# A change to a kernel

A Trainium2 kernel in raw Bass. Each change is traced through the code before it is run; then its result is given, and at the end why.

## The inputs

From the reference program:

~~~python
D_MODEL = 1024
BATCH = 1
SEQ = 1024
DEPTH = 1
N_MIXERS = 4
EPS = 1e-6
CONV_WIDTH = 31
HGRN_EXPAND = 128
HGRN_HEADS = D_MODEL // HGRN_EXPAND
HGRN_CHUNK = 64
POOL_WINDOWS = (2, 4, 8, 16)
POOL_GROUPS = len(POOL_WINDOWS)
POOL_DIM = D_MODEL // POOL_GROUPS
SB_HEADS = 16
SB_HEAD_DIM = D_MODEL // SB_HEADS
SB_BLOCK = 128
MOE_GROUPS = 4
MOE_EXPERTS_PER_GROUP = 8
MOE_EXPERTS = MOE_GROUPS * MOE_EXPERTS_PER_GROUP
MOE_TOP_K = 2
MOE_HIDDEN = D_MODEL // 2
MOE_BLOCK = 128
ATT_HEADS = 8
ATT_KV_HEADS = 2
ATT_HEAD_DIM = 128
ATT_GROUP = ATT_HEADS // ATT_KV_HEADS
ROPE_THETA = 500000.0
ROPE_FRACTION = 4
IDX_HEADS = 4
IDX_DIM = 64
TOPK_MAX = 256
Q_BLOCK = 128
SSM_EXPAND = 2
SSM_D_INNER = SSM_EXPAND * D_MODEL
SSM_HEAD_DIM = 64
SSM_HEADS = SSM_D_INNER // SSM_HEAD_DIM
SSM_GROUPS = 4
SSM_STATE = 128
SSM_CONV = 4
SSM_CHUNK = 128
N_BRANCHES = 2
ATT_Q_DIM = ATT_HEADS * ATT_HEAD_DIM
ATT_KV_DIM = ATT_KV_HEADS * ATT_HEAD_DIM
IDX_ROT_DIM = IDX_DIM // ROPE_FRACTION
def setup_inputs(seed=0):
    out = dict(first_inputs(seed))
    for name, value in second_inputs(seed + 1).items():
        if name != "x":
            out[name + "_2"] = value
    return out
def setup_inputs(seed=0):
    import zlib
    import numpy as np
    out = dict(_drawn_inputs(seed))
    spreads = {}
    factors = {'ada_b': 2.866,
     'norm_mix_g': 4.386,
     'norm_ffn_g': 2.873,
     'conv_b_in': 8.0,
     'conv_b_dw': 7.505,
     'conv_ln_g': 4.34,
     'conv_ln_b': 8.0,
     'moe_b_rg': 8.0,
     'moe_b_re': 8.0,
     'ada_b_2': 8.0,
     'q_norm_g_2': 8.0,
     'k_norm_g_2': 8.0,
     'idx_k_ln_g_2': 8.0,
     'idx_k_ln_b_2': 154.79,
     'conv_b_2': 8.0,
     'd_skip_2': 5.383,
     'ssm_norm_g_2': 3.398}
    for name, (base, spread) in spreads.items():
        noise = np.random.default_rng([zlib.crc32(name.encode()), seed]).standard_normal(out[name].shape)
        drawn = base * np.exp(spread * noise) if base else spread * noise
        out[name] = jnp.asarray(drawn.astype(out[name].dtype))
    for name, factor in factors.items():
        out[name] = (out[name] * factor).astype(out[name].dtype)
    return out
~~~

## The kernel

This version passes the check below. Parts that the changes do not touch are left out, as marked.

~~~python
import numpy as np
from contextlib import ExitStack
import concourse.bass as bass
from concourse import mybir
F32 = mybir.dt.float32
I32 = mybir.dt.int32
U32 = mybir.dt.uint32
BF16 = mybir.dt.bfloat16
F16 = mybir.dt.float16
ALU = mybir.AluOpType
ACT = mybir.ActivationFunctionType
AX = mybir.AxisListType
P = 128
D = 1024
S = 1024
KC = D // P
TT = S // P
HALF = 512
# ... lines 19 to 73 left out
class Core:
# ... lines 75 to 80 left out
    def sem(self, name):
        self.sems.append(self.nc.alloc_semaphore(name))
        return self.sems[-1]
# ... lines 84 to 134 left out
def modulation_stage(k):
    nc, ins = k.nc, k.ins
    slots, nbanks = 3, 6
    with ExitStack() as ctx:
        ring = k.sb("ada_ring", [P, slots, KC, HALF], ctx=ctx)
        parts, mod_mm = k.sb("mod_parts", [P, 2, HALF], ctx=ctx), k.sem("mod_mm")
# ... lines 141 to 148 left out
        squared, var_ready, std_ready, rstd_ready, normed_ready, transposed, turned = (k.sem(f"mix_{n}") for n in (
            "squared", "var", "std", "rstd", "normed", "transposed", "turned"))
        taps, pair, taps_ready = k.sb("taps_up", [P, KC, TAPS_ROW], ctx=ctx), k.taps_pair, k.taps_ready
        block = ctx.enter_context(nc.Block())
        groups = [(h, c) for h in range(2) for c in range(KC)]
        @block.sync
        def _(sp):
            x = ins["x"].rearrange("(p t) d -> p t d", t=TT)
            for t in range(TT):
                sp.dma_start(k.x_tok[:, t, :], x[:, t, :]).then_inc(x_in[t], 16)
            for n, j in enumerate(FIRST_PIECES):
                if n >= slots:
                    sp.wait_ge(ada_used, n - slots + 1)
                sp.dma_start(ring[:, n % slots], modulation_source(k, j)).then_inc(ada_in[n % slots], 16)
            for i in range(2):
                load_conv_weights(k, sp, i)
        @block.gpsimd
        def _(pool):
            w_dw = k.pv("conv_w_dw", 0, KC * CONV).rearrange("p (i j) -> p i j", j=CONV)
            nc.gpsimd.memset(taps[:, :, :], 0.0).then_inc(taps_ready, 1)
            pool.wait_ge(taps_ready, 1)
            pool.wait_ge(tables_in, 32)
            for j in range(CONV):
                at = CONV + RATE - 2 - j
                nc.gpsimd.tensor_scalar(taps[:, :, at:at + 1], w_dw[:, :, j:j + 1], W_UP, None, ALU.mult) \
                    .then_inc(taps_ready, 1)
            pool.wait_ge(taps_ready, CONV + 1)
            nc.gpsimd.tensor_copy(pair[:, :, 0, :], taps[:, :, :]).then_inc(taps_ready, 1)
            pool.wait_ge(taps_ready, CONV + 2)
            nc.gpsimd.tensor_tensor(pair[:, :, 1, :], taps[:, :, :], pair[:, :, 0, :], ALU.subtract) \
                .then_inc(taps_ready, 1)
        @block.scalar
        def _(act):
# ... lines 182 to 186 left out
            for t in range(TT):
# ... lines 188 to 190 left out
                nc.scalar.activation(sq[:, t % 2], k.x_tok[:, t, :], ACT.Square,
# ... lines 192 to 195 left out
            for t in range(TT):
                nc.scalar.activation(normed[:, t, :], k.x_tok[:, t, :], ACT.Copy, scale=ss[:, t:t + 1]) \
                    .then_inc(normed_ready, 1)
            act.wait_ge(mod_done, 1)
            for g, (h, c) in enumerate(groups):
                act.wait_ge(transposed, g + 1)
                nc.scalar.activation(k.y[:, c, h * HALF:(h + 1) * HALF], banks[g % nbanks][:, :], ACT.Copy,
                                     scale=k.gain[:, c:c + 1]).then_inc(turned, 1)
        @block.vector
        def _(dve):
# ... lines 206 to 211 left out
            for n, j in enumerate(FIRST_PIECES):
                dve.wait_ge(ada_in[n % slots], 16 * (n // slots + 1))
                if n >= 2:
                    dve.wait_ge(mod_mm, n - 1)
                modulation_products(k, step, ring[:, n % slots], parts[:, n % 2, :], j).then_inc(ada_used, 1)
                if n % 2:
                    at = KC if n == 1 else 0
                    dve.wait_ge(mod_mm, n + 1)
# ... lines 220 to 224 left out
        def _(pe):
            pe.wait_ge(tables_in, 32)
            def sums(n):
                pe.wait_ge(ada_used, n + 1)
                modulation_sums(k, mod_ps, parts[:, n % 2, :], FIRST_PIECES[n]).then_inc(mod_mm, 1)
            for g, (h, c) in enumerate(groups):
# ... lines 231 to 235 left out
                if g >= nbanks:
                    pe.wait_ge(turned, g - nbanks + 1)
# ... lines 238 to 246 left out
def low_part(nc, out, w, high):
    return nc.vector.scalar_tensor_tensor(out, in0=w, scalar=W_UP, in1=high, op0=ALU.mult, op1=ALU.subtract)
# ... lines 249 to 251 left out
def conv_stage(k):
    nc, ins = k.nc, k.ins
    with ExitStack() as ctx:
        w, w_in = k.cw, k.cw_in
        sums, ada_slot = k.late_sums, k.late_slot
# ... lines 257 to 271 left out
        mm_done, sig_done, u_done, small, dve_step = (k.sem(f"c_{n}") for n in ("mm", "sig", "u", "small", "dve"))
        high, low = (k.sem(f"c_{n}") for n in ("high", "low"))
# ... lines 274 to 277 left out
        band_ready, half_done, bias_mm = (k.sem(f"c_{n}") for n in ("band_ready", "half_done", "bias_mm"))
        block = ctx.enter_context(nc.Block())
        pieces = [(h, c) for h in range(2) for c in range(KC)]
# ... lines 281 to 320 left out
        def _(pool):
            def to_channels(i):
                pool.wait_ge(y_out, i + 1)
                if i >= 2:
                    pool.wait_ge(y_in[i % 2], 16 * CG * (i // 2))
                pool.dma_start(k.y_dram[i % 2], y_sb[:, i % 2]).then_inc(y_stored, 16)
                pool.wait_ge(y_stored, 16 * (i + 1))
                for g in range(CG):
                    pool.dma_start(k.y[g * CPG:(g + 1) * CPG, i, :].rearrange("c (b n) -> c b n", b=RATE),
                                 k.y_dram[i % 2, :, g].rearrange("(b c) n -> c b n", c=CPG)).then_inc(y_in[i % 2], 16)
            for i in range(last):
                to_channels(i)
            for n in range(2):
                pool.wait_ge(y_in[n], 16 * CG * (KC // 2 - n))
        @block.tensor
        def _(pe):
# ... lines 337 to 357 left out
            def biases():
# ... lines 359 to 362 left out
                done.then_inc(bias_mm, 1)
            for i in range(KC):
                pe.wait_ge(high, i + 1)
# ... lines 366 to 379 left out
                done.then_inc(mm_done, 1)
# ... lines 381 to 389 left out
        def _(act):
            def split(i):
                act.wait_ge(w_in[i % 2], 32 * (i // 2 + 1))
                if i >= 2:
                    act.wait_ge(mm_done, i - 1)
                high_part(nc, ws[:, 0, i % 2], w[:, i % 2]).then_inc(high, 1)
# ... lines 396 to 400 left out
            for h, c in pieces:
                span = slice(h * HALF, (h + 1) * HALF)
                nc.scalar.activation(k.hT[:, 0, c, span], k.y[:, c, span], ACT.Identity, bias=shift(c)).then_inc(h_high, 1)
            for i in range(KC):
                if i + 1 < KC:
                    split(i + 1)
                act.wait_ge(mm_done, i + 1)
# ... lines 408 to 424 left out
        def _(dve):
            step = chain(dve, dve_step)
            v = nc.vector
            def split(i):
                dve.wait_ge(high, i + 1)
# ... lines 430 to 450 left out
            for n, (h, c) in enumerate(pieces):
# ... lines 452 to 461 left out
            for i in range(KC):
# ... lines 463 to 478 left out
                else:
                    dve.wait_ge(bias_mm, 1)
# ... lines 481 to 488 left out
            dve.wait_ge(y_stored, 16 * (last - 1))
            for half in range(2):
                dve.wait_ge(half_done, 2 * last + half + 1)
                g = slice(half * (CG // 2), (half + 1) * (CG // 2))
                v.scalar_tensor_tensor(y_sb[:, last % 2, g], in0=conv_ps[:, :].rearrange("p (g n) -> p g n", g=CG)[:, g],
                                       scalar=1.0 / W_UP, in1=b_ph[:, g, last].unsqueeze(2).to_broadcast([P, CG // 2, P]),
                                       op0=ALU.mult, op1=ALU.add).then_inc(y_out, 1)
def front_stage(k):
# ... lines 497 to 503 stand in the diff
        sq = cells(k, 6 * UNIT, 4 * HALF).rearrange("p (a n) -> p a n", a=4)
        gated = cells(k, 6 * UNIT + 4 * HALF, 2 * D).rearrange("p (a d) -> p a d", a=2)
        ws = arena_units(k, 4, 2).bitcast(F16).rearrange("p (a c n) -> p a c n", a=2, c=KC)
        normed = arena_units(k, 3).rearrange("p (t d) -> p t d", t=4)
        ring = [arena_units(k, n).rearrange("p (c n) -> p c n", c=KC) for n in (2, 1)]
        sums, gate = sb("sums", [P, 4, HALF]), sb("gate", [P, D])
        rstd, mean1 = sums[:, 0:2], sums[:, 2]
        ss, eps, zeros = sb("ss", [P, TT]), sb("eps", [P, 1]), gated[:, 1, :]
        wl, lws = sb("wl", [P, KC, NL]), sb("lws", [P, 2, KC, NL], F16)
        mean_ps, var_ps = k.mean_ps, k.ps("f_var", [P, HALF], ctx=ctx)
        small = k.ps("f_small", [P, HALF], ctx=ctx)
        mod_ps, bias_ps = small[:, 0:72], small[:, 72:72 + NL]
        lg_ps = small[:, 128:128 + TT * NL].rearrange("p (t n) -> p t n", t=TT)
        acc = [k.ps(f"f_acc{i}", [P, D], ctx=ctx)[:, :] for i in range(2)] + [mean_ps[:, :, :].rearrange("p a n -> p (a n)")]
        turned_ps = acc[2]
# ... lines 519 to 537 stand in the diff
        tile_hT = lambda n, t, h: k.hT[:, n, 4 * h:4 * h + 4, t * P:(t + 1) * P]
        turned_of = lambda h: turned_ps[:, h * HALF:(h + 1) * HALF].rearrange("p (c q) -> p c q", q=P)
        @block.sync
        def _(sp):
            for c in range(KC):
                sp.dma_start(w[:, c, :], ins["conv_w_out"][c * P:(c + 1) * P, :]).then_inc(w_in[c], 16)
            sp.dma_start(k.router_w[:, :, :], ins["router_w"].rearrange("(p c) n -> p c n", c=KC)).then_inc(k.router_in, 16)
            sp.dma_start(k.router_b[:, :], ins["router_b"].partition_broadcast(P)).then_inc(k.router_in, 16)
            sp.dma_start(k.router_rows[:, :], ins["rows"].partition_broadcast(P)).then_inc(k.router_in, 16)
            sp.dma_start(k.token_ids[:, :], ins["token_ids"]).then_inc(k.router_in, 16)
            sp.wait_ge(mod_mm, 1)
            sp.dma_start(k.x_tok[:, :, :], ins["x"].rearrange("(p t) d -> p t d", t=TT)).then_inc(k.x_again, 16)
            sp.wait_ge(zero_sb, 1)
            zero_fill(k, sp, zeros, zeroed)
            sp.wait_ge(low, 4)
            sp.dma_start(ring[0], modulation_source(k, pieces[0])).then_inc(ada_in[0], 16)
            sp.wait_ge(h_low, 2 * KC)
            sp.dma_start(ring[1], modulation_source(k, pieces[1])).then_inc(ada_in[1], 16)
            load_gate(k, sp, 0)
            for n in range(2, len(pieces)):
                sp.wait_ge(ada_used, n - 1)
                sp.dma_start(ring[n % 2], modulation_source(k, pieces[n])).then_inc(ada_in[n % 2], 16)
            sp.wait_ge(ada_used, len(pieces) - 1)
            load_up(k, sp, 0)
            sp.wait_ge(ada_used, len(pieces))
# ... lines 563 to 580 stand in the diff
                pe.wait_ge(squared, KC * h + c + 1)
                if h == 1 and c == 0:
                    pe.wait_ge(var_sb, 1)
                nc.tensor.matmul(var_ps[:, :], lhsT=k.const("mean_d"), rhs=sq[:, c % 4], start=c == 0,
                                 stop=c == KC - 1).then_inc(sq_used, 1)
            def products(t, c):
                for h in range(2):
                    last = product(nc, acc[acc_of[t]][:, h * HALF:(h + 1) * HALF],
# ... lines 589 to 591 left out
            def turn(t):
                pe.wait_ge(normed_ready, t + 1)
                if t == 0:
                    pe.wait_ge(gated_done, 3)
                for h in range(2):
# ... lines 597 to 602 left out
                    last.then_inc(turned, 1)
# ... lines 604 to 613 left out
            def late_sums(n):
                pe.wait_ge(ada_used, n + 1)
                modulation_sums(k, mod_ps, sums[:, n % 4, :], pieces[n]).then_inc(late_mm, 1)
# ... lines 617 to 619 left out
            for n, j in enumerate(SECOND_PIECES):
                last = modulation_sums(k, mod_ps, k.late_sums[:, n, :], j)
            last.then_inc(mod_mm, 1)
            for c in range(KC):
                variance(0, c)
            pe.wait_ge(mod_ready, 1)
# ... lines 626 to 629 left out
            last.then_inc(gate_mm, 1)
            pe.wait_ge(gate_sb, 1)
            pe.wait_ge(mean_free, 1)
            for c in range(KC):
                pe.wait_ge(high, c + 1)
# ... lines 635 to 637 left out
                for t in range(3):
                    last = products(t, c)
                    if c == KC - 1:
                        last.then_inc(mm_done, 1)
                if c:
                    variance(1, c - 1)
            variance(1, KC - 1)
# ... lines 645 to 649 left out
            last.then_inc(bias_mm, 1)
            for t in range(3, TT):
                pe.wait_ge(gated_done, held[t] + 1)
                for c in range(KC):
                    if t == 4:
                        pe.wait_ge(h_high, KC + c + 1)
                        pe.wait_ge(h_low, KC + c + 1)
                    last = products(t, c)
                last.then_inc(mm_done, 1)
                for n in turns_behind.get(t, ()):
# ... lines 660 to 669 stand in the diff
            v = nc.vector
            step = chain(dve, dve_step)
            def centre(h, c):
                v.tensor_tensor(y(h, c), y(h, c), mean1 if h else mean_ps[:, 0, :], ALU.subtract).then_inc(centred, 1)
            def weight_low(c):
                dve.wait_ge(high, c + 1)
                low_part(nc, ws[:, 1, c, :], w[:, c, :], ws[:, 0, c, :]).then_inc(low, 1)
            def variance(h):
                dve.wait_ge(sq_used, KC * (h + 1))
                v.tensor_scalar(rstd[:, h], var_ps[:, :], EPS, None, ALU.add).then_inc(var_sb, 1)
            def invert(h):
                dve.wait_ge(std_done, h + 1)
                step(v.reciprocal(rstd[:, h], rstd[:, h]))
# ... lines 683 to 688 left out
            def gate_rows(t):
                dve.wait_ge(mm_done, t + 1)
                if t == 1:
                    dve.wait_ge(zeroed, 64)
                elif t >= 2:
                    dve.wait_ge(added, t - 1)
                v.tensor_tensor(gated[:, t % 2], acc[acc_of[t]], gate[:, :], ALU.mult).then_inc(gated_done, 1)
# ... lines 696 to 698 left out
            def turned_low(t):
                for h in range(2):
                    dve.wait_ge(t_high, 2 * t + h + 1)
                    v.tensor_tensor(tile_hT(1, t, h), turned_of(h), tile_hT(0, t, h), ALU.subtract).then_inc(t_low, 1)
            def piece(n):
                dve.wait_ge(ada_in[n % 2], 16 * (n // 2 + 1))
                if n >= 4:
                    dve.wait_ge(late_mm, n - 3)
                modulation_products(k, step, ring[n % 2], sums[:, n % 4, :], pieces[n]).then_inc(ada_used, 1)
            v.memset(eps[:, :], EPS).then_inc(small_sb, 1)
            dve.wait_ge(mean_done, 1)
            for c in range(KC):
                centre(0, c)
            dve.wait_ge(mean_done, 2)
            v.tensor_copy(mean1, mean_ps[:, 1, :]).then_inc(mean_free, 1)
# ... lines 714 to 723 stand in the diff
                if c + 1 < KC:
                    scale(0, c + 1)
                hidden_low(0, c)
                if c + 2 < KC:
                    weight_low(c + 2)
                centre(1, c)
            gate_rows(0)
            variance(1)
            gate_rows(1)
            invert(1)
# ... lines 734 to 741 left out
            dve.wait_ge(k.router_in, 64)
            dve.wait_ge(k.row_gain_in, 32)
            v.tensor_tensor(wl[:, :, :], k.router_w[:, :, :],
                            k.row_gain[:, 0, :].unsqueeze(2).to_broadcast([P, KC, NL]), ALU.mult).then_inc(folded, 1)
            dve.wait_ge(bias_mm, 1)
            step(v.tensor_tensor(k.router_b[:, :], k.router_b[:, :], bias_ps, ALU.add))
            dve.wait_ge(l_high, 1)
            low_part(nc, lws[:, 1].rearrange("p c n -> p (c n)"), wl[:, :, :].rearrange("p c n -> p (c n)"),
# ... lines 750 to 762 stand in the diff
                                   in1=k.router_b[:, :].unsqueeze(1).to_broadcast([P, TT, NL]), op0=ALU.mult, op1=ALU.add)
            v.tensor_tensor(k.mod[:, 40:48], mod_ps[:, 40:48], k.pv("ada_b", 40, 8), ALU.add)
            step(v.tensor_tensor(k.mod[:, 48:72], mod_ps[:, 48:72], k.pv("ada_b_2", 0, 24), ALU.add))
            step(modulated_gain(k, 2))
        @block.scalar
        def _(act):
            def weight_high(c):
                act.wait_ge(w_in[c], 16)
                high_part(nc, ws[:, 0, c, :], w[:, c, :]).then_inc(high, 1)
# ... lines 772 to 777 left out
            def root(h):
                act.wait_ge(var_sb, h + 1)
                nc.scalar.activation(rstd[:, h], rstd[:, h], ACT.Sqrt).then_inc(std_done, 1)
# ... lines 781 to 787 left out
            def row_root(t):
                slot = normed[:, t % 4, :]
                act.wait_ge(added, t + 1)
# ... lines 791 to 793 left out
                if t >= 4:
                    act.wait_ge(k.normed_stored, 16 * t)
                    act.wait_ge(turned, 2 * (t - 3))
                nc.scalar.activation(slot, k.x_tok[:, t, :], ACT.Square, accum_out=ss[:, t:t + 1]).then_inc(row_squared, 1)
# ... lines 798 to 800 left out
            def normalise(t):
                act.wait_ge(row_rstd, t + 1)
                nc.scalar.activation(normed[:, t % 4, :].rearrange("p (c q) -> p q c", c=KC),
                                     k.x_tok[:, t, :].rearrange("p (q c) -> p q c", c=KC), ACT.Copy, scale=ss[:, t:t + 1]) \
                    .then_inc(normed_ready, 1)
                act.wait_ge(normed_ready, t + 1)
                act.dma_start(k.normed_dram[t * P:(t + 1) * P, :], normed[:, t % 4, :]).then_inc(k.normed_stored, 16)
            def turned_high(t):
# ... lines 809 to 819 stand in the diff
                act.dma_start(k.row_gain_dram[n].rearrange("(c p) -> p c", p=P), of,
                              allow_slow_non_contiguous=True).then_inc(k.row_gain_out, 16)
            for c in range(KC):
                hidden(0, c)
                if c + 2 < KC:
                    weight_high(c + 2)
                if c:
                    square(1, c - 1)
            square(1, KC - 1)
            root(1)
# ... lines 830 to 832 left out
                              allow_slow_non_contiguous=True).then_inc(k.row_gain_in, 16)
            for t in range(2):
                row_root(t)
            for c in range(KC):
                hidden(1, c)
            row_root(2)
            for t in range(3):
                normalise(t)
# ... lines 841 to 852 stand in the diff
            pool.wait_ge(k.x_again, 16)
            for t in range(TT):
# ... lines 855 to 862 stand in the diff
    with ExitStack() as ctx:
        sb = lambda n, s, d=F32: k.sb(f"r_{n}", s, d, ctx=ctx)
        lg, rows, tokid = k.logits, k.router_rows, k.token_ids
        ones16, before16 = sb("ones16", [P, P], F16), sb("before16", [P, P], F16)
        el, tmp = sb("el", [P, TT, EXPERTS]), sb("tmp", [P, TT, EXPERTS])
        oh1, oh2 = sb("oh1", [P, TT, EXPERTS]), sb("oh2", [P, TT, EXPERTS])
        mask = sb("mask", [P, TT + 1, EXPERTS], F16)
        goh, gex = sb("goh", [P, TT, GROUPS]), sb("gex", [P, TT, GROUPS])
# ... lines 871 to 873 left out
        dest_f, blk, low = sb("dest_f", [P, 2, TT]), sb("blk", [P, 2, TT]), sb("low", [P, 2, TT])
        unit, count = sb("unit", [P, TABLE_ROWS]), sb("count", [P, TABLE_ROWS])
        low_hot, blk_hot = sb("low_hot", [P, 2, TT, BLOCK], F16), sb("blk_hot", [P, 2, TT, TABLE_ROWS], F16)
        pos_ps = k.ps("r_pos_ps", [P, TT + 1, EXPERTS], ctx=ctx)
        cnt_ps = pos_ps[:, TT, :]
        tab_ps = k.ps("r_tab_ps", [BLOCK, TABLE_ROWS], ctx=ctx)
        ex_in, ex_done, e2_in, e2_done = (k.sem(f"r_{n}") for n in (
            "ex_in", "ex_done", "e2_in", "e2_done"))
        gate_ps, gate_mm = k.ps("r_gate_ps", [P, D], ctx=ctx), k.sem("r_gate_mm")
        mask_ready, pos_done, hot, tab_done, tables16, dve_step = (k.sem(f"r_{n}") for n in (
# ... lines 884 to 889 stand in the diff
                last = nc.tensor.matmul(gate_ps[:, c * P:(c + 1) * P],
                                        lhsT=k.mod[:, 5 * KC + c:5 * KC + c + 1].to_broadcast([P, P]),
                                        rhs=k.const("ident"), start=True, stop=True)
            last.then_inc(gate_mm, 1)
            pe.wait_ge(mask_ready, 1)
            pe.wait_ge(tables16, 3)
            nc.tensor.matmul(pos_ps[:, :, :], lhsT=before16[:, :], rhs=mask[:, :, :], start=True, stop=False)
            for t in range(TT):
# ... lines 898 to 908 left out
        def _(act):
            act.wait_ge(ex_in, 1)
            nc.scalar.activation(gex[:, :, :], gex[:, :, :], ACT.Exp).then_inc(ex_done, 1)
            act.wait_ge(e2_in, 1)
            nc.scalar.activation(e2[:, :], e2[:, :], ACT.Exp).then_inc(e2_done, 1)
            act.wait_ge(gate_mm, 1)
            for half in range(2):
                rows_of = slice(half * BLOCK, (half + 1) * BLOCK)
                nc.scalar.copy(k.gate_half[rows_of, :], gate_ps[rows_of, half * HALF:(half + 1) * HALF])
# ... lines 918 to 988 left out
        def _(pool):
            nc.gpsimd.memset(mask[:, TT, :], 0.0).then_inc(tables16, 1)
            nc.gpsimd.tensor_copy(before16[:, :], k.const("before")).then_inc(tables16, 1)
            nc.gpsimd.tensor_copy(ones16[:, :], k.const("ones")).then_inc(tables16, 1)
# ... lines 993 to 1006 left out
def alloc_expert_weights(k):
# ... lines 1008 to 1011 left out
    k.g_in, k.u_in, k.d_in = ([k.nc.alloc_semaphore(f"m_{n}_in{i}") for i in range(WEIGHT_SLOTS)] for n in ("g", "u", "d"))
def load_gate(k, eng, e):
    s = e % WEIGHT_SLOTS
    eng.dma_start(k.wg[s][:, :, :], k.ins["moe_w_gate"][turn_of(e)].rearrange("(p c) n -> p c n", c=KC)).then_inc(k.g_in[s], 16)
def load_up(k, eng, e):
    s = e % WEIGHT_SLOTS
    eng.dma_start(k.wu[s][:, :, :], k.ins["moe_w_up"][turn_of(e)].rearrange("(p c) n -> p c n", c=KC)).then_inc(k.u_in[s], 16)
def load_down(k, eng, e):
    s = e % WEIGHT_SLOTS
    eng.dma_start(k.wd[s][:, :, :], k.ins["moe_w_down"][turn_of(e)].rearrange("(c p) n -> p c n", p=P)).then_inc(k.d_in[s], 16)
def experts_stage(k):
# ... lines 1023 to 1025 left out
    with ExitStack() as ctx:
# ... lines 1027 to 1041 left out
        block = ctx.enter_context(nc.Block())
# ... lines 1043 to 1045 left out
        def _(sp):
# ... lines 1047 to 1055 left out
            for e in range(WEIGHT_SLOTS, EXPERTS):
                used = end(sp, e - WEIGHT_SLOTS)
                sp.wait_ge(gu_done, 4 * used)
                load_gate(k, sp, e)
                load_up(k, sp, e)
                sp.wait_ge(y_done, 2 * used)
                load_down(k, sp, e)
# ... lines 1063 to 1076 left out
        def _(pool):
            blocks = end(pool, EXPERTS - 1)
            def fetch(n, column):
                nc.gpsimd.tensor_copy(idx[:, :], column).then_inc(idx_ready, 1)
                pool.wait_ge(idx_ready, n + 1)
                pool.sem_inc(turn, 1)
                nc.gpsimd.indirect_dma_start(
                    out=xg[:, :], out_offset=None, in_=k.normed_dram,
                    in_offset=bass.IndirectOffsetOnAxis(ap=idx[:, 0:1], axis=0)).then_inc(x_in, 16)
            pool.wait_ge(k.normed_stored, 16 * TT)
            fetch(0, k.slot_token[:, 0:1])
            with pool.Fori(1, blocks + 1) as n:
                pool.wait_ge(xt_done, n)
                fetch(n, k.slot_token[:, bass.ds(n, 1)])
        @block.tensor
        def _(pe):
# ... lines 1093 to 1131 left out
            for e in range(EXPERTS):
                behind = end(pe, e)
                pe.wait_ge(k.g_in[e % WEIGHT_SLOTS], 16 * (e // WEIGHT_SLOTS + 1))
                pe.wait_ge(k.u_in[e % WEIGHT_SLOTS], 16 * (e // WEIGHT_SLOTS + 1))
                with pe.Fori(first, behind) as n:
# ... lines 1137 to 1141 left out
                first = behind
# ... lines 1143 to 1160 left out
        def _(dve):
# ... lines 1162 to 1164 left out
            def turned(n):
# ... lines 1166 to 1171 left out
            turned(0)
            with dve.Fori(0, blocks) as n:
# ... lines 1174 to 1177 left out
                turned(n + 1)
# ... lines 1179 to 1181 left out
def alloc_routing(k, ctx):
    k.dest = k.sb("dest", [P, 2, TT], U32, ctx=ctx)
    k.row_gain, k.row_gain_in, k.row_gain_out = (k.sb("row_gain", [P, 2, KC], ctx=ctx), k.nc.alloc_semaphore("row_gain_in"),
                                                 k.nc.alloc_semaphore("row_gain_out"))
# ... lines 1186 to 1196 left out
    k.first_dram = k.nc.dram_tensor("x_first", (S, D), F32, kind="Internal").ap()
# ... lines 1198 to 1213 left out
def tokens_stage(k):
    nc, ins = k.nc, k.ins
    with ExitStack() as ctx:
# ... lines 1217 to 1245 left out
        high, low = k.sem("q_high"), k.sem("q_low")
        pos_in, small_in, mm_done, raw_done, tr_done, tr_out = (k.sem(f"q_{n}") for n in (
            "pos_in", "small_in", "mm_done", "raw_done", "tr_done", "tr_out"))
# ... lines 1249 to 1254 left out
        x_stored = [k.sem(f"q_x_stored{n}") for n in range(2)]
        h_turned, h_full, h_high, h_low = (k.sem(f"q_h_{n}") for n in ("turned", "full", "high", "low"))
# ... lines 1257 to 1260 left out
        block = ctx.enter_context(nc.Block())
        @block.sync
        def _(sp):
            sp.dma_start(pos_i[:, :], ins["positions"]).then_inc(pos_in, 16)
            sp.dma_start(freq[:, :], ins["freq"].partition_broadcast(P)).then_inc(pos_in, 16)
            sp.dma_start(final, ins["final_g"].partition_broadcast(P)).then_inc(final_in, 16)
            sp.dma_start(gq[:, 0, :], ins["q_norm_g"].partition_broadcast(P)).then_inc(small_in, 16)
            sp.dma_start(gq[:, 1, :], ins["k_norm_g"].partition_broadcast(P)).then_inc(small_in, 16)
            sp.dma_start(lnr[:, 0, :], ins["idx_ln_g"].partition_broadcast(P)).then_inc(small_in, 16)
            sp.dma_start(lnr[:, 1, :], ins["idx_ln_b"].partition_broadcast(P)).then_inc(small_in, 16)
            for t in range(TT):
                sp.wait_ge(second, t + 1)
                sp.dma_start(k.x_dram[t * P:(t + 1) * P, :], row0[:, t % 2]).then_inc(x_stored[t % 2], 16)
            for n in range(2):
                sp.wait_ge(x_stored[n], 16 * TT // 2)
        @block.tensor
        def _(pe):
            def turn(t):
# ... lines 1279 to 1283 left out
                for c in range(KC):
                    last = nc.tensor.transpose(tp[:, c // 4, (c % 4) * P:(c % 4 + 1) * P],
                                               k.x_tok[:, t, c * P:(c + 1) * P], k.const("ident"))
# ... lines 1287 to 1301 left out
            def span_product(t, n, c):
# ... lines 1303 to 1306 left out
                if c == KC - 1:
                    last.then_inc(mm_done, 1)
# ... lines 1309 to 1313 left out
            for c in range(KC):
                pe.wait_ge(high, c + 1)
# ... lines 1316 to 1332 left out
        def _(act):
            def split(c):
# ... lines 1335 to 1337 left out
                high_part(nc, w_rest[:, 0, c, :], w[:, S:TOKEN_COLS]).then_inc(high, 1)
            def squares(t):
                act.wait_ge(summed, t + 1)
                nc.scalar.activation(row1[:, :], k.x_tok[:, t, :], ACT.Square,
# ... lines 1342 to 1366 left out
            def evacuate(t, n):
                a, b = spans[n]
                act.wait_ge(mm_done, 4 * t + n + 1)
# ... lines 1370 to 1444 left out
        def _(pool):
            def fetch0(t):
                if t >= 2:
                    pool.wait_ge(x_stored[t % 2], 16 * (t // 2))
# ... lines 1449 to 1457 left out
            def weigh(t):
                pool.wait_ge(summed, t + 1)
                nc.gpsimd.tensor_tensor(row0[:, t % 2], k.x_tok[:, t, :], final, ALU.mult).then_inc(weighed, 1)
# ... lines 1461 to 1493 left out
        def _(dve):
            step = chain(dve, dve_step)
            v = nc.vector
            def split(c):
                dve.wait_ge(high, c + 1)
# ... lines 1499 to 1501 left out
            def add_rows(t):
                x = k.x_tok[:, t, :]
                if t == 0:
                    dve.wait_ge(k.x_natural, 16)
# ... lines 1506 to 1519 left out
            def normalise(t):
# ... lines 1521 to 1524 left out
                v.tensor_scalar(k.x_tok[:, t, :], row0[:, s], rstd[:, s, 1:2], None, ALU.mult).then_inc(normed, 1)
# ... lines 1526 to 1623 left out
def select_stage(k):
    nc, ins = k.nc, k.ins
    first = TOPK // P
    with ExitStack() as ctx:
# ... lines 1628 to 1632 left out
        high, low = k.sem("s_high"), k.sem("s_low")
# ... lines 1634 to 1650 left out
        stored, relu_sb = [k.sem(f"s_stored{n}") for n in range(2)], k.sem("s_relu_sb")
        groups = [range(0, 2), range(2, 6)]
        share = [range(i, i + 1) for i in range(len(blocks) - 1)] + [range(len(blocks) - 1, n_jobs)]
        block = ctx.enter_context(nc.Block())
        @block.sync
        def _(sp):
            for j in range(n_jobs):
                if j >= 2:
                    sp.wait_ge(low, j - 1)
                sp.dma_start(w[:, j % 2], ins["w_gates"][j]).then_inc(w_in[j % 2], 16)
                if j >= KC + 2:
                    sp.wait_ge(pj_out, j - 1)
                    sp.dma_start(k.gates_dram[j - KC - 2], sig[j % 2]).then_inc(stored[j % 2], 16)
            for j in range(n_jobs, n_jobs + 2):
                sp.wait_ge(pj_out, j - 1)
                sp.dma_start(k.gates_dram[j - KC - 2], sig[j % 2]).then_inc(stored[j % 2], 16)
            for n in range(2):
                sp.wait_ge(stored[n], 16 * (n_jobs - KC) // 2)
        @block.tensor
        def _(pe):
            for i, b in enumerate(blocks):
# ... lines 1672 to 1682 left out
                for j in share[i]:
                    pe.wait_ge(high, j + 1)
# ... lines 1685 to 1693 left out
        def _(act):
            def split(j):
# ... lines 1696 to 1700 left out
                nc.scalar.copy(ws[:, 0, j % 2], w[:, j % 2]).then_inc(high, 1)
            split(0)
            for i, b in enumerate(blocks):
# ... lines 1704 to 1714 left out
                for j in share[i]:
# ... lines 1716 to 1718 left out
                    if j >= KC + 2:
                        act.wait_ge(stored[j % 2], 16 * ((j - KC) // 2))
# ... lines 1721 to 1723 left out
        def _(pool):
            nc.gpsimd.tensor_scalar(future[:, :], k.const("before"), -BIG, None, ALU.mult).then_inc(fut, 1)
            pool.wait_ge(fut, 1)
            def split(j):
                pool.wait_ge(high, j + 1)
# ... lines 1729 to 1801 left out
        block = ctx.enter_context(nc.Block())
# ... lines 1803 to 1841 left out
        def _(act):
            def exps(m):
                n, _ = causal(jobs[m][0])
                act.wait_ge(neg, m + 1)
                nc.scalar.activation(sm[:, m % 4, 0:n], sm[:, m % 4, 0:n], ACT.Exp, bias=nb[:, m % 4:m % 4 + 1],
                                     scale=scale, accum_out=rs[:, m % 4:m % 4 + 1]).then_inc(exped, 1)
            for m in range(-3, len(jobs)):
                if 0 <= m + 1 < len(jobs):
                    n, _ = causal(jobs[m + 1][0])
                    act.wait_ge(t_done, m + 2)
                    if m + 1 >= 2:
                        act.wait_ge(o_done, m)
                    nc.scalar.copy(pT[:, (m + 1) % 2, 0:n], t_ps[:, 0:n]).then_inc(t_out, 1)
                if m + 3 < len(jobs):
                    exps(m + 3)
# ... lines 1857 to 1889 left out
def branch_att_stage(k):
    nc, ins = k.nc, k.ins
    with ExitStack() as ctx:
# ... lines 1893 to 1896 left out
        gated = k.x_tok[:, :, :].rearrange("p t d -> p (t d)").rearrange("p (c s) -> p c s", c=KC)
# ... lines 1898 to 1900 left out
        done, out, high, low, o_high, o_low = (k.sem(f"ba_{n}") for n in ("done", "out", "high", "low", "o_high", "o_low"))
# ... lines 1902 to 1907 left out
        block = ctx.enter_context(nc.Block())
        @block.sync
        def _(sp):
            for j in range(KC):
                if j >= 2:
                    sp.wait_ge(high, j - 1)
                    sp.wait_ge(low, j - 1)
                sp.dma_start(w[:, j % 2], ins["w_branch_att"][j]).then_inc(w_in[j % 2], 16)
                if j == 1:
                    sp.dma_start(rows[:, 0, :], ins["dt_bias"].partition_broadcast(P)).then_inc(r_in, 16)
                    sp.dma_start(rows[:, 1, :], ins["a_log"].partition_broadcast(P)).then_inc(r_in, 16)
                    sp.dma_start(k.d_skip[:, :], ins["d_skip"].partition_broadcast(P)).then_inc(r_in, 16)
                    sp.dma_start(gated[:, :, :], k.gates_dram[0:KC].rearrange("c p s -> p c s")).then_inc(g_in, 16)
            for j in range(KC):
                sp.wait_ge(out, j + 1)
                sp.dma_start(k.gates_dram[j], gated[:, j, :]).then_inc(k.att_stored, 16)
        @block.tensor
        def _(pe):
            for j in range(KC):
                pe.wait_ge(high, j + 1)
# ... lines 1928 to 1945 left out
        def _(act):
            def split(j):
# ... lines 1948 to 1950 left out
                high_part(nc, ws[:, 0, j % 2], w[:, j % 2]).then_inc(high, 1)
# ... lines 1952 to 1970 left out
        def _(dve):
# ... lines 1972 to 1996 left out
            def split(j):
                dve.wait_ge(high, j + 1)
# ... lines 1999 to 2047 left out
def ssm_inputs_stage(k, g):
# ... lines 2049 to 2051 left out
    with ExitStack() as ctx:
# ... lines 2053 to 2061 left out
        pads, pj_done, u_done, conv, act_done, tr_done, tr_out, dve_step, high, low = (
            k.sem(f"i{g}_{n}") for n in ("pads", "pj_done", "u_done", "conv", "act_done", "tr_done",
                                        "tr_out", "dve_step", "high", "low"))
# ... lines 2065 to 2068 left out
        block = ctx.enter_context(nc.Block())
        @block.sync
        def _(sp):
            for j, tile in enumerate(tiles):
                if j >= 3:
                    sp.wait_ge(high, splits(j - 2))
                    sp.wait_ge(low, splits(j - 2))
                if j or g == 0:
                    sp.dma_start(raw(j), ins["w_xbc"][tile]).then_inc(w_in[j % 2] if j else first_in, 16)
                if j == 2:
                    if g == 0:
                        sp.wait_ge(low, 1)
                    sp.dma_start(k.w_z, ins["w_z"][:, g * GW:(g + 1) * GW].rearrange("(c p) n -> p c n", p=P)) \
                        .then_inc(wz_in, 16)
                    sp.dma_start(k.w_branch[:, D:5 * D].rearrange("p (c n) -> p c n", c=4),
                                 ins["w_branch_ssm"][g * GW:(g + 1) * GW, :].rearrange("(c p) n -> p c n", p=P)) \
                        .then_inc(wb_in, 16)
        @block.gpsimd
        def _(pool):
            pool.wait_ge(low, splits(4))
            pool.wait_ge(pj_done, 5)
            for t in range(2):
                segment_operand(k, g, t).then_inc(pool_done, 1)
            pool.wait_ge(low, splits(5))
            pool.wait_ge(tr_done, 8)
            pool.wait_ge(tr_out, 8)
            for t in range(2):
                for last in chunk_values(k, g, t):
                    last.then_inc(pool_done, 1)
        @block.tensor
        def _(pe):
# ... lines 2100 to 2108 left out
            for j in range(6):
                if splits(j):
                    pe.wait_ge(high, splits(j))
# ... lines 2112 to 2133 left out
        def _(dve):
# ... lines 2135 to 2139 left out
            def split(j):
                dve.wait_ge(high, splits(j))
# ... lines 2142 to 2172 left out
        def _(act):
            def split(j):
# ... lines 2175 to 2180 left out
                high_part(nc, ws[j % 2][:, 0], raw(j)).then_inc(high, 1)
# ... lines 2182 to 2246 left out
        before = lambda j: max((i for i in range(j) if bank_of[i] == bank_of[j]), default=None)
        block = ctx.enter_context(nc.Block())
# ... lines 2249 to 2251 left out
            def _(sp):
                sp.dma_start(k.w_first[:, :, :], ins["w_xbc"][xbc_tiles(g + 1)[0]]).then_inc(next_in, 16)
                sp.wait_ge(next_in, 16)
# ... lines 2255 to 2266 left out
        def _(pool):
            for t in range(2, TT):
                pool.wait_ge(q["seg_done"], t - 1)
                segment_operand(k, g, t).then_inc(q["A_done"], 1)
                pool.wait_ge(q["yd_done"], 2 * t - 2)
                pool.wait_ge(q["st_done"], t - 1)
                pool.wait_ge(q["y_done"], t - 1)
                values = chunk_values(k, g, t)
                values[1].then_inc(q["pool_in"], 1)
                values[2].then_inc(q["xd_done"], 1)
# ... lines 2277 to 2471 left out
def merge_out_stage(k, gate_cols, out_dram):
    nc, ins = k.nc, k.ins
    with ExitStack() as ctx:
# ... lines 2475 to 2483 left out
        x_in, stored = k.sem("mg_x_in"), k.sem("mg_stored")
        high, low, mul, summed, m_high, m_low = (k.sem(f"mg_{n}") for n in (
            "high", "low", "mul", "summed", "m_high", "m_low"))
        gate_mm, gate_sb, mm_done, gated_done, added = (k.sem(f"mg_{n}") for n in (
            "gate_mm", "gate_sb", "mm", "gated_done", "added"))
        block = ctx.enter_context(nc.Block())
        @block.sync
        def _(sp):
# ... lines 2492 to 2503 left out
            for t in range(TT):
                sp.wait_ge(added, t + 1)
                sp.dma_start(out_dram[t * P:(t + 1) * P, :], x[:, t, :]).then_inc(stored, 16)
            sp.wait_ge(stored, 16 * TT)
        @block.tensor
        def _(pe):
# ... lines 2510 to 2513 left out
            last.then_inc(gate_mm, 1)
# ... lines 2515 to 2520 left out
            pe.wait_ge(gate_sb, 1)
            for c in range(KC):
                pe.wait_ge(high, c + 1)
# ... lines 2524 to 2526 left out
                for t in range(4):
                    last = products(t, c)
                    if c == KC - 1:
                        last.then_inc(mm_done, 1)
            for t in range(4, TT):
                pe.wait_ge(gated_done, t - 3)
                for c in range(KC):
                    last = products(t, c)
                last.then_inc(mm_done, 1)
        @block.scalar
        def _(act):
            act.wait_ge(gate_mm, 1)
            nc.scalar.activation(gate[:, :], gate_ps[:, :], ACT.Copy, scale=1.0 / W_UP).then_inc(gate_sb, 1)
            for c in range(KC):
                act.wait_ge(w_in[c], 16)
                high_part(nc, ws[:, 0, c, :], w[:, c % 4, :]).then_inc(high, 1)
                act.wait_ge(summed, c + 1)
                nc.scalar.copy(merged[:, 0, c, :], att[:, c % 4]).then_inc(m_high, 1)
        @block.vector
        def _(dve):
            def split(c):
                dve.wait_ge(high, c + 1)
# ... lines 2549 to 2558 left out
            dve.wait_ge(gate_sb, 1)
            for t in range(TT):
                dve.wait_ge(mm_done, t + 1)
                if t >= 2:
                    dve.wait_ge(added, t - 1)
                nc.vector.tensor_tensor(gated[:, t % 2], acc[t % 4][:, :], gate[:, :], ALU.mult).then_inc(gated_done, 1)
        @block.gpsimd
        def _(pool):
            for c in range(KC):
                pool.wait_ge(m_high, c + 1)
                nc.gpsimd.tensor_tensor(merged[:, 1, c, :], att[:, c % 4], merged[:, 0, c, :], ALU.subtract) \
                    .then_inc(m_low, 1)
            pool.wait_ge(x_in, 16)
            for t in range(TT):
                pool.wait_ge(gated_done, t + 1)
                nc.gpsimd.tensor_tensor(x[:, t, :], x[:, t, :], gated[:, t % 2], ALU.add).then_inc(added, 1)
def mixer_program(nc, ins, out):
    with ExitStack() as ctx:
# ... lines 2577 to 2589 left out
        k.att_stored = nc.alloc_semaphore("att_stored")
        k.x_natural, k.normed_stored = nc.alloc_semaphore("x_natural"), nc.alloc_semaphore("normed_stored")
        with ExitStack() as first:
            k.x_tok = k.sb("x_tok", [P, TT, D], ctx=first)
            alloc_routing(k, first)
            k.y = k.sb("conv_y", [P, KC, S], ctx=first)
            with ExitStack() as means:
                with ExitStack() as cw:
# ... lines 2598 to 2603 left out
                    late = k.x_tok[:, :, :].rearrange("p t d -> p (t d)")
                    k.late_slot = late[:, 0:KC * HALF].rearrange("p (c n) -> p c n", c=KC)
                    k.late_sums = late[:, KC * HALF:(KC + len(SECOND_PIECES)) * HALF].rearrange("p (n d) -> p n d", d=HALF)
# ... lines 2607 to 2624 left out
            k.qT = k.x_tok[:, :, :].rearrange("p t (h q) -> p t h q", q=P)
# ... lines 2626 to 2696 left out
~~~

## The check

Each version is built for the chip and then run in the instruction-level simulator with its race detector on. The run must end, and the outputs must be finite and agree with the reference within bounds. A version can fail by a data race, a semaphore race, a deadlock, NaN or inf, wrong values, a read of memory that it has not written, or a refusal by the build. The simulator fills memory that was never written with NaN and refuses most reads of bytes that still belong to an earlier tile.

## Change 1, to the kernel above

~~~diff
--- before.py
+++ after.py
@@ -497,7 +497,6 @@
     nc, ins, w = k.nc, k.ins, k.next_w
     NL = GROUPS + EXPERTS
     x_to = k.first_dram.rearrange("(p t) d -> p t d", t=TT)
-    natural = k.first_dram.rearrange("(q p) d -> p q d", p=P)
     pieces = THIRD_PIECES
     with ExitStack() as ctx:
         sb = lambda n, s, d=F32: k.sb(f"f_{n}", s, d, ctx=ctx)
@@ -519,19 +518,21 @@
         acc_of, held = [0, 1, 2, 0, 1, 0, 1, 0], {3: 0, 4: 1, 5: 3, 6: 4, 7: 5}
         turns_behind = {4: (0, 1), 5: (2, 3), 6: (4,), 7: (5, 6)}
         pieces_behind = {3: (0,), 4: (1, 2), 5: (3, 4, 5), 6: (6, 7)}
+        sums_behind = {5: (0,), 6: (1, 2, 3), 7: (4, 5, 6)}
         w_in = [k.sem(f"f_w_in{c}") for c in range(KC)]
         ada_in = [k.sem(f"f_ada_in{i}") for i in range(2)]
         (mean_done, mean_free, centred, squared, sq_used, var_sb, std_done, scaled, activated, h_high, h_low) = (
             k.sem(f"f_{n}") for n in ("mean_done", "mean_free", "centred", "squared", "sq_used", "var_sb", "std_done",
                                       "scaled", "activated", "h_high", "h_low"))
-        (mod_mm, mod_ready, bias_mm, gate_mm, gate_sb, high, low, mm_done, gated_done, added, stored) = (
+        (mod_mm, mod_ready, bias_mm, gate_mm, gate_sb, high, low, mm_done, gated_done, added) = (
             k.sem(f"f_{n}") for n in ("mod_mm", "mod_ready", "bias_mm", "gate_mm", "gate_sb", "high", "low", "mm_done",
-                                      "gated_done", "added", "stored"))
+                                      "gated_done", "added"))
         (ada_used, late_mm, folded, l_high, l_low, row_squared, row_std, row_rstd, normed_ready, turned, t_high, t_low,
          lg_done, zero_sb, zeroed, small_sb, dve_step) = (
             k.sem(f"f_{n}") for n in ("ada_used", "late_mm", "folded", "l_high", "l_low", "row_squared", "row_std",
                                       "row_rstd", "normed_ready", "turned", "t_high", "t_low", "lg_done", "zero_sb",
                                       "zeroed", "small_sb", "dve_step"))
+        k.x_stored = nc.alloc_semaphore("x_stored")
         block = ctx.enter_context(nc.Block())
         y = lambda h, c: k.y[:, c, h * HALF:(h + 1) * HALF]
         hT = lambda n, h, c: k.hT[:, n, c, h * HALF:(h + 1) * HALF]
@@ -563,18 +564,6 @@
             load_gate(k, sp, 1)
             sp.wait_ge(mm_done, TT)
             load_down(k, sp, 0)
-            sp.wait_ge(k.normed_stored, 16 * TT)
-            sp.wait_ge(turned, 2 * TT)
-            load_up(k, sp, 1)
-            load_down(k, sp, 1)
-            sp.wait_ge(added, TT)
-            load_down(k, sp, 2)
-            sp.wait_ge(stored, 16 * TT)
-            sp.dma_start(k.x_tok[:, :, :], natural).then_inc(k.x_natural, 16)
-            sp.wait_ge(lg_done, 1)
-            load_gate(k, sp, 2)
-            load_up(k, sp, 2)
-            sp.wait_ge(zeroed, 64)
         @block.tensor
         def _(pe):
             def variance(h, c):
@@ -660,10 +649,11 @@
                     turn(n)
                     if n:
                         logits(n - 1)
-                for n in pieces_behind.get(t - 1, ()):
+                for n in sums_behind.get(t, ()):
                     late_sums(n)
             turn(TT - 1)
             logits(TT - 2)
+            late_sums(len(pieces) - 1)
             logits(TT - 1).then_inc(lg_done, 1)
         @block.vector
         def _(dve):
@@ -714,10 +704,10 @@
             dve.wait_ge(mod_mm, 1)
             step(v.tensor_tensor(k.mod[:, 16:40], mod_ps[:, 16:40], k.pv("ada_b", 16, 24), ALU.add))
             modulated_gain(k, 1).then_inc(mod_ready, 1)
+            variance(0)
             weight_low(0)
-            variance(0)
+            invert(0)
             weight_low(1)
-            invert(0)
             dve.wait_ge(mean_free, 1)
             scale(0, 0)
             for c in range(KC):
@@ -750,13 +740,16 @@
                      lws[:, 0].rearrange("p c n -> p (c n)")).then_inc(l_low, 1)
             for t in range(3, TT):
                 gate_rows(t)
-                if t == TT - 1:
-                    turned_low(5)
+                for n in turns_behind.get(t, ()) if t < TT - 1 else (5,):
+                    turned_low(n)
+                behind = pieces_behind.get(t, ())
+                for n in behind[:1]:
+                    piece(n)
                 row_scale(t)
-                for n in turns_behind.get(t, ()) if t < TT - 1 else (6, 7):
-                    turned_low(n)
-                for n in pieces_behind.get(t, ()):
+                for n in behind[1:]:
                     piece(n)
+            for n in (6, 7):
+                turned_low(n)
             dve.wait_ge(late_mm, len(pieces))
             dve.wait_ge(lg_done, 1)
             v.scalar_tensor_tensor(k.logits[:, :, :], in0=lg_ps, scalar=1.0 / W_UP,
@@ -809,11 +802,11 @@
                 for h in range(2):
                     act.wait_ge(turned, 2 * t + h + 1)
                     nc.scalar.copy(tile_hT(0, t, h), turned_of(h)).then_inc(t_high, 1)
-            weight_high(0)
             for c in range(KC):
                 square(0, c)
+            weight_high(0)
+            root(0)
             weight_high(1)
-            root(0)
             act.wait_ge(gate_mm, 1)
             nc.scalar.activation(gate[:, :], acc[0], ACT.Copy, scale=1.0 / W_UP).then_inc(gate_sb, 1)
             for n, of in enumerate((k.gain[:, KC:2 * KC], k.mod[:, 3 * KC:4 * KC])):
@@ -841,12 +834,12 @@
             act.wait_ge(folded, 1)
             high_part(nc, lws[:, 0], wl[:, :, :]).then_inc(l_high, 1)
             for t in range(3, TT):
-                if t == TT - 1:
-                    turned_high(5)
+                for n in turns_behind.get(t, ()) if t < TT - 1 else (5,):
+                    turned_high(n)
                 row_root(t)
                 normalise(t)
-                for n in turns_behind.get(t, ()) if t < TT - 1 else (6, 7):
-                    turned_high(n)
+            for n in (6, 7):
+                turned_high(n)
         @block.gpsimd
         def _(pool):
             nc.gpsimd.memset(zeros, 0.0).then_inc(zero_sb, 1)
@@ -855,8 +848,7 @@
                 pool.wait_ge(gated_done, t + 1)
                 nc.gpsimd.tensor_tensor(k.x_tok[:, t, :], k.x_tok[:, t, :], gated[:, t % 2], ALU.add).then_inc(added, 1)
                 pool.wait_ge(added, t + 1)
-                pool.dma_start(x_to[:, t, :], k.x_tok[:, t, :]).then_inc(stored, 16)
-            pool.wait_ge(stored, 16 * TT)
+                pool.dma_start(x_to[:, t, :], k.x_tok[:, t, :]).then_inc(k.x_stored, 16)
 def router_stage(k):
     nc, ins = k.nc, k.ins
     NL = GROUPS + EXPERTS
@@ -884,6 +876,16 @@
             "mask_ready", "pos_done", "hot", "tab_done", "tables16", "dve_step"))
         desc_g, desc_e = rows[:, 0:GROUPS], rows[:, GROUPS:NL]
         block = ctx.enter_context(nc.Block())
+        @block.sync
+        def _(sp):
+            sp.wait_ge(k.normed_stored, 16 * TT)
+            load_up(k, sp, 1)
+            load_down(k, sp, 1)
+            load_down(k, sp, 2)
+            sp.wait_ge(k.x_stored, 16 * TT)
+            sp.dma_start(k.x_tok[:, :, :], k.first_dram.rearrange("(q p) d -> p q d", p=P)).then_inc(k.x_natural, 16)
+            load_gate(k, sp, 2)
+            load_up(k, sp, 2)
         @block.tensor
         def _(pe):
             for c in range(KC):
~~~

### Trace

1. The hunks, in order.
   - Front: `natural` is dropped.
   - A new table `sums_behind` appears. The semaphore `stored` becomes the persistent `k.x_stored`.
   - The sync tail is removed: waits on `normed_stored`, `turned`, `added`, `stored`, `lg_done` and `zeroed`, the `x_tok` reload, and the loads of up 1, down 1, down 2, gate 2 and up 2.
   - PE: `late_sums` follows `sums_behind`, and sum 7 sits between `logits(6)` and `logits(7)`.
   - DVE: `variance(0)` and `invert(0)` move around `weight_low(0)` and `weight_low(1)`. In the loop `turned_low` precedes `row_scale`, and one piece precedes it too.
   - ACT: squares come before `weight_high(0)`, `root(0)` before `weight_high(1)`, and `turned_high` before `row_root`.
   - Pool: the stores increment `k.x_stored`, and the tail wait is gone.
   - Router: a new sync body holds the moved loads.

2. Start-up order. ACT now runs eight squares, `weight_high(0)`, `root(0)`, `weight_high(1)`. DVE runs `variance(0)` (waits `sq_used` 8), `weight_low(0)` (waits `high` 1), `invert(0)` (waits `std_done` 1), `weight_low(1)` (waits `high` 2). PE issues all eight `variance(0, c)` before `pe.wait_ge(mod_ready, 1)`, so `sq_used` 8 needs only the squares. `root(0)` waits `var_sb` 1, which DVE signals before it needs `high`. `weight_high(0)` needs only `w_in[0]`. There is no cycle. `scale(0, 0)` follows the `step` in `invert(0)`, so the reciprocal has landed. The order of `low` increments, which gates `ring[0]` at 4, is still c = 0, 1, 2, 3.

3. Does the last piece count agree? The final reads cover `mod` columns 40 to 72, 32 columns of 128, which is 4096 values or 8 pieces of 512. `pieces_behind` names 0 to 7. `sums_behind` names 0 to 6 and the tail adds 7. `late_mm` reaches 8, as DVE awaits.

4. Loop at t = 3 and 4. DVE: `gate_rows(3)`, `piece(0)`, `row_scale(3)`. `piece(0)` writes `sums` slot 0, which was `rstd[0]`. The readers of `rstd` are the scales, whose results ACT and `hidden_low` consume long before, so the slot is free. At t = 4 DVE does `gate_rows(4)` (`mm_done` 5, `added` 3), `turned_low(0)`, `turned_low(1)`, `piece(1)`, `row_scale(4)`, `piece(2)`. ACT does `turned_high(0)`, `turned_high(1)`, then `row_root(4)`. `turn(0)` needs `normed_ready` 1 and `gated_done` 3, both earlier. `turn(1)` reuses the turned banks after `turned_low(0)`, which waits for nothing from `row_root(4)`. The trip closes.

5. Loop at t = 5, the tightest. Can `piece(4)` and `piece(5)` wait for sums that PE reaches only after DVE moves on?
   - `piece(4)` needs `late_mm` 1, that is `late_sums(0)`, after PE's `turn(2)` and `turn(3)` at t = 5. Those need `normed_ready` 4 and `turned_low(2)`, both already passed by DVE.
   - `piece(5)` needs `late_mm` 2, that is `late_sums(1)`, at PE t = 6. PE there waits `gated_done` 5 (row 4, done), multiplies, then `turn(4)` needs `normed_ready` 5. `normalise(4)` needs `row_scale(4)`, done at t = 4. The banks are free after `turned_low(3)`, done. `late_sums(1)` needs `ada_used` 2, done.
   The wait is met without anything behind `piece(5)`.

6. Loop at t = 6. `piece(6)` needs `late_mm` 3, from `late_sums(2)`, with `ada_used` 3 done at t = 4. `piece(7)` needs `late_mm` 4, from `late_sums(3)`, with `ada_used` 4 done at t = 5. `row_scale(6)` stands before `piece(7)`. Slots n % 4: piece 7 takes slot 3 after sum 3 is read.

7. Loop at t = 7 and the tail. PE signals `mm_done` 8, then `turn(5)`, `turn(6)`. DVE's `gate_rows(7)` uses that, and `turned_low(5)` uses `turned_high(5)`, which ACT does before `row_root(7)`. `turn(6)` needs `normed_ready` 7, from `row_scale(6)`. `row_root(7)` needs `turned` 8, from `turn(3)`. `turn(7)` needs `normalise(7)` and `turned_low(6)`; ACT does `turned_high(6)` after `normalise(7)`. `late_sums(7)` needs `ada_used` 8. Everything ends. The interior waits of `turn` and `logits` are left out, but the order of turns is the old one.

8. PSUM bank `small` holds `mod_ps`, `bias_ps` and `lg_ps`. By the Trainium skill's PSUM page a start flag clears the bank's bits in the written quadrants, so an open group would be damaged. `late_sums(7)` stands between two whole `logits` calls, as earlier sums stand between calls, and no group is split by the new order as far as is printed. Could PE write the bank while DVE reads `bias_ps`? The first later writer is `logits(0)`, behind `turned_low(0)`, which follows that DVE read. DVE's last reads follow `late_mm` 8 and `lg_done`.

9. Removed sync waits. `turned`, `added` and `lg_done` count engine instructions of the front block, and the moved loads now stand in the next block, after every engine's stream has ended. `zeroed` 64 is still awaited by DVE in `gate_rows(1)` before it overwrites `gated[:, 1]`. Two DMA families stay in flight where their engines' bodies end: the last `normed` stores and the `x_tok` stores.

10. Those two families. In the router the `normed` source is overwritten only by weight loads, and the router's sync first does `sp.wait_ge(k.normed_stored, 16 * TT)`. Experts' pool waits for the same 128 before gathering. For x, eight stores give 128 on `k.x_stored`; the router waits 128 before it writes `k.x_tok` and reads `first_dram`. The Trainium skill's DMA page says only the full count means landed, and the total is awaited, not a partial one. Both source and DRAM bytes are ordered. `k.x_stored` does not go through `k.sem`, so a stage-end clear of `k.sems` does not reach it before the router's wait.

11. Do the moved loads hit router buffers? The old code filled the same weight slots and `x_tok` before the router ran, and their contents had to survive it, so the `r_` tensors cannot overlap them. The printed router lines do not touch `x_tok` or `hT`. `x_natural` 16 is awaited by `add_rows(0)` later; slot-2 weights are awaited through `g_in`, `u_in`, `d_in`. Whether a left-out router line also defines a sync body cannot be seen. One persistent semaphore replaces one of the stage's, a growth of one.

12. Weighing. No wait is without its increment, and each in-flight DMA has a full wait before reuse. The riskiest access is the `x_tok` reload in the router, closed by `sp.wait_ge(k.x_stored, 16 * TT)`. The riskiest wait is `piece(5)`, closed by `late_sums(1)` at PE t = 6. The forecast is that the version passes.

Verdict before the run: it passes the check (chance of passing: 83 in 100).

### Result

The version passed the check. It also gave the right result on a Trainium2 chip.

## Why change 1 passed

A near version deadlocked:

~~~text
DeadlockException: Deadlock detected!
simulate(): machine quiescent with 19 timeline(s) still parked — deadlock:
  core 0 I-2895: parked on SemWait { wait: SyncWait { sync_type: semaphore, id: 203, ant_name: Some("f_ada_used"), wait_mode: sem_ge_imm, wait_value: Some(2), wait_reg: None }, receive_overhead_ns: 0 }
  core 0 I-3294: parked on SemWait { wait: SyncWait { sync_type: semaphore, id: 213, ant_name: Some("f_t_high"), wait_mode: sem_ge_imm, wait_value: Some(1), wait_reg: None }, receive_overhead_ns: 12 }
[cut]
~~~

From that version to this one:

~~~diff
--- before.py
+++ after.py
@@ -533,5 +533,5 @@
                                       "row_rstd", "normed_ready", "turned", "t_high", "t_low", "lg_done", "zero_sb",
                                       "zeroed", "small_sb", "dve_step"))
-        k.x_stored = k.sem("x_stored")
+        k.x_stored = nc.alloc_semaphore("x_stored")
         block = ctx.enter_context(nc.Block())
         y = lambda h, c: k.y[:, c, h * HALF:(h + 1) * HALF]
@@ -835,10 +835,10 @@
             high_part(nc, lws[:, 0], wl[:, :, :]).then_inc(l_high, 1)
             for t in range(3, TT):
-                if t == TT - 1:
-                    turned_high(5)
+                for n in turns_behind.get(t, ()) if t < TT - 1 else (5,):
+                    turned_high(n)
                 row_root(t)
                 normalise(t)
-                for n in turns_behind.get(t, ()) if t < TT - 1 else (6, 7):
-                    turned_high(n)
+            for n in (6, 7):
+                turned_high(n)
         @block.gpsimd
         def _(pool):
~~~

The weakest place is the relative order of ACT and DVE in the loop from t = 3. The change makes DVE call `turned_low(n)` before `row_scale(t)`. ACT must therefore call `turned_high(n)` before the wait in `normalise(t)`. The new order puts it before `row_root(t)` as well, which `for n in turns_behind.get(t, ()) if t < TT - 1 else (5,):` ensures.

The near version had the new DVE order with the old ACT order. At t = 4, DVE ran `turned_low(0)`, which waits for `t_high` 1. ACT would signal that only after `normalise(4)`, whose `row_rstd` 5 comes from `row_scale(4)` (its body is left out; the names and the order show it), behind the DVE wait. This is a cycle. The message shows `f_t_high` with wait value 1, which fits `turned_low(0)` and PE's `turn(1)` alike. The wait on `f_ada_used` 2 is likely sync before it loads piece 3: only `piece(0)` had run. ACT's own wait is in the cut part.

The deciding rule is the code's in-order streams and waits. The kernel before the change was protected by the matching order on both engines: `row_scale` and `normalise` first, turned halves afterwards, except that at the last trip turn 5 came first on both.

The piece waits also hold: `piece(5)` needs `late_mm` 2, and `late_sums(1)` at PE t = 6 needs only earlier DVE work. The near diff also gives `x_stored` a semaphore outside `k.sem`; the deadlock shows nothing about that.

The trace in hindsight. The forecast was right. Step 4 decided it, by running `turned_high(0)` before `row_root(4)`; steps 5 to 7 recount correctly, including `turned` 8 and `late_mm` 2 to 4.

Step 9 is false in "Two DMA families stay in flight": `load_down(k, sp, 0)` is also issued after the last wait of that sync body, so where the bodies end there are at least three. The wait of its later reader on `d_in` is in left-out lines, here and in step 11; the pass shows that the result is unaffected.

Step 10's "overwritten only by weight loads" and its account of the `k.sems` clear rest on left-out lines, as does step 4's reading of `turn`. The run settles the doubts about the interior waits, a second sync body and the router's memory for this version.

To carry over. When a change moves a wait for another engine's result ahead of work that the other engine awaits, run one middle trip on both engines. Check that the producer's signal was moved ahead of its own wait too.
